# A change to a kernel

A Trainium2 kernel in Tile. Each change is traced through the code before it is run; then its result is given, and at the end why.

## The inputs

From the reference program:

~~~python
D_MODEL = 1024
BATCH = 1
SEQ = 256
DEPTH = 2
HEAD_DIM = 64
ROT_DIM = HEAD_DIM // 4
ROPE_THETA = 500000.0
DIFF_HEADS = 4
DIFF_VDIM = 2 * HEAD_DIM
SB_HEADS = 8
MOBA_HEADS = 8
MOBA_BLOCK = 256
MOBA_TOPK = 3
MOBA_Q_CHUNK = 64
Q_BLOCK = 128
FFN_DIM = 2816
NORM_EPS = 1e-6
DIFF_QK_W = DIFF_HEADS * 2 * HEAD_DIM
DIFF_W = DIFF_HEADS * DIFF_VDIM
SB_W = SB_HEADS * HEAD_DIM
MOBA_W = MOBA_HEADS * HEAD_DIM
IN_SIZES = (DIFF_QK_W, DIFF_QK_W, DIFF_W, SB_W, SB_W, SB_W, MOBA_W, MOBA_W, MOBA_W, D_MODEL, D_MODEL, D_MODEL)
IN_W = 3 * (DIFF_QK_W + DIFF_QK_W // 2) + 3 * SB_W + 3 * MOBA_W - 3 * (DIFF_QK_W // 2) + 3 * D_MODEL - 3 * DIFF_QK_W + DIFF_QK_W * 2 + DIFF_W
kernel_name = "hybrid_diff_stickbreak_moba_macaron"
_drawn_inputs = setup_inputs
def setup_inputs(seed: int = 0) -> dict:
    key = jax.random.key(seed)
    ks = jax.random.split(key, 24)
    f32 = jnp.float32
    def nrm(k, shape, fan_in):
        return jax.random.normal(k, shape, f32) * (fan_in ** -0.5)
    def gain(k, shape):
        return 1.0 + 0.02 * jax.random.normal(k, shape, f32)
    L, D = DEPTH, D_MODEL
    return {
        "x": jax.random.normal(ks[0], (BATCH, SEQ, D), f32),
        "w_in": nrm(ks[1], (L, D, IN_W), D),
        "w_diff_o": nrm(ks[2], (L, DIFF_W, D), DIFF_W),
        "w_sb_o": nrm(ks[3], (L, SB_W, D), SB_W),
        "w_moba_o": nrm(ks[4], (L, MOBA_W, D), MOBA_W),
        "w_out": nrm(ks[5], (L, D, D), D),
        "lam_q1": 0.1 * jax.random.normal(ks[6], (L, HEAD_DIM), f32),
        "lam_k1": 0.1 * jax.random.normal(ks[7], (L, HEAD_DIM), f32),
        "lam_q2": 0.1 * jax.random.normal(ks[8], (L, HEAD_DIM), f32),
        "lam_k2": 0.1 * jax.random.normal(ks[9], (L, HEAD_DIM), f32),
        "diff_norm_g": gain(ks[10], (L, DIFF_VDIM)),
        "ffn1_wg": nrm(ks[11], (L, D, FFN_DIM), D),
        "ffn1_wu": nrm(ks[12], (L, D, FFN_DIM), D),
        "ffn1_wd": nrm(ks[13], (L, FFN_DIM, D), FFN_DIM),
        "ffn2_wg": nrm(ks[14], (L, D, FFN_DIM), D),
        "ffn2_wu": nrm(ks[15], (L, D, FFN_DIM), D),
        "ffn2_wd": nrm(ks[16], (L, FFN_DIM, D), FFN_DIM),
        "g_ffn1_pre": gain(ks[17], (L, D)),
        "g_ffn1_post": gain(ks[18], (L, D)),
        "g_mix_pre": gain(ks[19], (L, D)),
        "g_mix_post": gain(ks[20], (L, D)),
        "g_ffn2_pre": gain(ks[21], (L, D)),
        "g_ffn2_post": gain(ks[22], (L, D)),
    }
def setup_inputs(seed=0):
    import zlib
    import numpy as np
    out = dict(_drawn_inputs(seed))
    spreads = {}
    factors = {'lam_q2': 3.227,
     'diff_norm_g': 3.524,
     'g_ffn1_post': 3.798,
     'g_mix_post': 2.82,
     'g_ffn2_pre': 4.358,
     'g_ffn2_post': 18.982}
    for name, (base, spread) in spreads.items():
        noise = np.random.default_rng([zlib.crc32(name.encode()), seed]).standard_normal(out[name].shape)
        drawn = base * np.exp(spread * noise) if base else spread * noise
        out[name] = __import__('jax').numpy.asarray(drawn.astype(out[name].dtype))
    for name, factor in factors.items():
        out[name] = (out[name] * factor).astype(out[name].dtype)
    return out
~~~

## The kernel

This version passes the check below.

~~~python
import math
from contextlib import ExitStack
import concourse.bass as bass
import concourse.tile as tile
from concourse import mybir
from concourse._compat import with_exitstack
F32 = mybir.dt.float32
F32R = mybir.dt.float32r
BF16 = mybir.dt.bfloat16
AF = mybir.ActivationFunctionType
ALU = mybir.AluOpType
AX = mybir.AxisListType
PSUM = bass.MemoryType.PSUM
P = 128
D = 1024
KD = D // P
SEQ = 256
NT = SEQ // P
L = 2
FF = 2816
FC = 256
NFC = FF // FC
HEADS = 8
HD = 64
ROT = 16
EPS = 1e-6
BIG = 1.0e30
BLK = 2048
FFN_BLKS = 3 * NFC
IN_CHUNKS = 15
MIX_BLKS = 2 * IN_CHUNKS + 6 + 4
LAYER_BLKS = 2 * FFN_BLKS + MIX_BLKS
LAG = 4
AHEAD = 2
W_BUFS = 6
RAW_BUFS = 2
SPLIT = 1024
RAMP = 4
TICK = 2
C_ID, C_MS, C_MZ, C_TRI, C_ONE, C_ROPE = 0, 128, 256, 384, 512, 640
C_W = C_ROPE + NT * 2 * ROT
class Stream:
    def __init__(self, nc, wall, raw, wp):
        self.nc, self.wall, self.raw, self.wp = nc, wall, raw, wp
        self.raws, self.ready = {}, {}
        self.n = 0
    def load(self, i):
        nc = self.nc
        if i not in self.raws:
            w = self.raws[i] = self.raw.tile([P, BLK], F32, tag="raw", name=f"raw{i}")
            step = BLK // 2 if i == 0 else BLK
            for c in range(0, BLK, step):
                nc.sync.dma_start(w[:, c:c + step], self.wall[i, :, c:c + step])
        return self.raws[i]
    def upto(self, j):
        nc = self.nc
        while self.n < min(j, L * LAYER_BLKS):
            i = self.n
            w = self.load(i)
            hi = self.wp.tile([P, BLK], F32R, tag="whi", name=f"whi{i}")
            lo = self.wp.tile([P, BLK], F32R, tag="wlo", name=f"wlo{i}")
            for c in range(0, BLK, SPLIT):
                c = slice(c, c + SPLIT)
                nc.scalar.activation(hi[:, c], w[:, c], AF.Copy)
                nc.vector.tensor_sub(lo[:, c], w[:, c], hi[:, c].bitcast(F32))
            self.ready[i] = (hi, lo)
            self.n += 1
    def get(self, j):
        self.upto(j + 1)
        return self.ready[j]
@with_exitstack
def trunk(ctx: ExitStack, tc, x, wall, gpre, gpost, lamv, dgain, cst, out):
    nc = tc.nc
    cp = ctx.enter_context(tc.tile_pool(name="const", bufs=1))
    raw = ctx.enter_context(tc.tile_pool(name="raw", bufs=RAW_BUFS))
    wp = ctx.enter_context(tc.tile_pool(name="w", bufs=W_BUFS))
    sp = ctx.enter_context(tc.tile_pool(name="act", bufs=2))
    ps = ctx.enter_context(tc.tile_pool(name="ps", bufs=2, space=PSUM))
    warm = cp.tile([P, 1], F32, tag="warm", name="warm")
    nc.gpsimd.memset(warm, 0.0)
    nc.scalar.activation(warm, warm, AF.Silu)
    xs = [cp.tile([P, D], F32, tag=f"x{t}", name=f"x{t}") for t in range(NT)]
    for h in (0, D // 2):
        nc.sync.dma_start(xs[0][:, h:h + D // 2], x[:P, h:h + D // 2])
    ident = cp.tile([P, P], F32, tag="ident", name="ident")
    nc.scalar.dma_start(ident, cst[:, C_ID:C_ID + P])
    gains = {}
    def gain(kind, i):
        if (kind, i) not in gains:
            src = gpre if kind == "pre" else gpost
            g = sp.tile([P, D], F32, tag="gain", name=f"g{kind}{i}", bufs=2)
            nc.sync.dma_start(g, bass.AP(tensor=src.tensor, offset=src.offset + i * D,
                                         ap=[[0, P], [1, D]]))
            gains[kind, i] = g
        return gains[kind, i]
    gain("pre", 0)
    w = Stream(nc, wall, raw, wp)
    w.load(0)
    nc.sync.dma_start(xs[1], x[P:, :])
    w.load(1)
    cs = sp.tile([P, C_W], F32, tag="mg", name="cs", bufs=2)
    nc.sync.dma_start(cs, cst)
    lv = sp.tile([P, L, 4, HD], F32, tag="mg", name="lv", bufs=2)
    nc.sync.dma_start(lv, bass.AP(tensor=lamv.tensor, offset=lamv.offset,
                                  ap=[[0, P], [1, L * 4 * HD]]))
    dg = cp.tile([P, L], F32, tag="dg", name="dg")
    nc.sync.dma_start(dg, dgain)
    nhalf = cp.tile([P, 4], F32, tag="nhalf", name="nhalf")
    nc.gpsimd.memset(nhalf, -0.5)
    def rstd_of(ssq, n, k, scale, name, tag="rstd"):
        r = sp.tile([P, k], F32, tag=tag, name=name, bufs=4)
        nc.gpsimd.tensor_scalar(r, ssq, scale ** -2 / n, EPS * scale ** -2, op0=ALU.mult, op1=ALU.add)
        nc.gpsimd.tensor_tensor(r, r, nhalf[:, :k], op=ALU.pow)
        return r
    def sumsq(src, n, name):
        junk = sp.tile([P, n], F32, tag="t4", name=name + "j", bufs=4)
        s = sp.tile([P, 1], F32, tag="ssq", name=name + "s", bufs=4)
        nc.scalar.activation(junk, src, AF.Square, accum_out=s)
        return s
    side, waiting = [], []
    def tick():
        for task in waiting:
            if next(task, side) is side:
                side.remove(task)
        waiting.clear()
    def start(task):
        next(task)
        side.append(task)
        return task
    def finish(task):
        for _ in task:
            pass
    def pair(nk, name, tag, bufs):
        return [sp.tile([P, nk, P], F32R, tag=tag + c, name=name + c, bufs=bufs) for c in "hl"]
    def split_T(src, dst, a, n, name):
        hi, lo = (d[:, a:a + n] for d in dst)
        pt = ps.tile([P, 4, P], F32, tag="tr", name=name)
        for k in range(n):
            nc.tensor.transpose(pt[:, k, :], src[:, (a + k) * P:(a + k + 1) * P], ident)
        nc.scalar.activation(hi, pt[:, :n], AF.Copy)
        nc.vector.tensor_sub(lo, pt[:, :n], hi.bitcast(F32))
    def split_T_later(src, dst, a, n, name):
        yield
        split_T(src, dst, a, n, name)
    def prenorm(t, i, name):
        xg = sp.tile([P, D], F32, tag="t4", name=name + "g", bufs=4)
        nc.vector.tensor_mul(xg, xs[t], gain("pre", i))
        r = rstd_of(sumsq(xs[t], D, name), D, 1, 1.0, name + "r", "rpre")
        yield
        xT = pair(KD, name + "T", "xT", NT)
        for a in (0, 4):
            split_T(xg, xT, a, 4, f"{name}p{a}")
        yield
        return xT, r
    def postnorm(t, acc, i, scale, name):
        ssq = sumsq(acc, D, name)
        r = rstd_of(ssq, D, 1, scale, name + "r")
        y = sp.tile([P, D], F32, tag="t4", name=name + "y", bufs=4)
        nc.vector.scalar_tensor_tensor(y, acc, r, gain("post", i), op0=ALU.mult, op1=ALU.mult)
        nc.vector.tensor_add(xs[t], xs[t], y)
    def mm3(o, xT, k, wblk, kk, width, first, last):
        xh, xl = xT
        wh, wl = (b.rearrange("p (k n) -> p k n", n=width) for b in wblk)
        banks = range(0, width, 512)
        for n in banks:
            nc.tensor.matmul(o[:, n:n + 512], xh[:, k, :], wh[:, kk, n:n + 512],
                             start=first, stop=False)
            nc.tensor.matmul(o[:, n:n + 512], xh[:, k, :], wl[:, kk, n:n + 512],
                             start=False, stop=False)
        for n in banks:
            nc.tensor.matmul(o[:, n:n + 512], xl[:, k, :], wh[:, kk, n:n + 512],
                             start=False, stop=last)
    def proj(o, xT, j, nhb):
        for hb in range(nhb):
            wb = w.get(j + hb)
            for kk in range(4):
                mm3(o, xT, 4 * hb + kk, wb, kk, 512, hb == 0 and kk == 0,
                    hb == nhb - 1 and kk == 3)
                if kk == TICK:
                    tick()
            if hb < nhb - 1:
                yield
    def wide(acc, xT, k0, j, first, last):
        wb = w.get(j)
        for kk in range(2):
            mm3(acc, xT, k0 + kk, wb, kk, D, first and kk == 0, last and kk == 1)
            if kk == TICK // 2:
                tick()
    def ffn(t, l, which, j):
        nm = f"f{l}{which}{t}"
        xT, r = yield from prenorm(t, 3 * l + (0 if which == 0 else 2), nm)
        acc = ps.tile([P, D], F32, tag="acc", name=nm + "acc")
        hs = {}
        def down(c):
            wide(acc, hs.pop(c), 0, jd[c], c == 0, c == NFC - 1)
        ju, jd, n = {}, {}, j
        for c in range(NFC):
            ju[c] = n
            n += 2
            if c:
                jd[c - 1] = n
                n += 1
        jd[NFC - 1] = n
        for c in range(NFC):
            gu = ps.tile([P, 512], F32, tag="gu", name=f"{nm}gu{c}")
            yield from proj(gu, xT, ju[c], 2)
            s = sp.tile([P, FC], F32, tag="tok", name=f"{nm}s{c}", bufs=4)
            nc.scalar.activation(s, gu[:, :FC], AF.Silu, scale=r)
            h = sp.tile([P, FC], F32, tag="tok", name=f"{nm}h{c}", bufs=4)
            nc.vector.scalar_tensor_tensor(h, gu[:, FC:], r, s, op0=ALU.mult, op1=ALU.mult)
            hs[c] = pair(FC // P, f"{nm}hT{c}", "mT", 4)
            start(split_T_later(h, hs[c], 0, FC // P, f"{nm}hp{c}"))
            yield
            if c:
                down(c - 1)
                yield
        down(NFC - 1)
        postnorm(t, acc, 3 * l + (0 if which == 0 else 2), 0.5, nm + "o")
    rope_t = cp.tile([P, NT * 2 * ROT], F32, tag="rope", name="rope_t")
    rope = rope_t.rearrange("p (t k r) -> p t k r", t=NT, k=2)
    ident_b = cp.tile([P, P], BF16, tag="identb", name="ident_b")
    mask_s = cp.tile([P, P], BF16, tag="masks", name="mask_s")
    mask_z = cp.tile([P, P], BF16, tag="maskz", name="mask_z")
    tri = cp.tile([P, 2, P], F32R, tag="tri", name="tri")
    lam = cp.tile([P, L], F32, tag="lam", name="lam")
    lsum = cp.tile([P, L, 2], F32, tag="lsum", name="lsum")
    def constants():
        nc.vector.tensor_copy(rope_t, cs[:, C_ROPE:C_W])
        nc.vector.tensor_copy(ident_b, ident)
        for m, c in ((mask_s, C_MS), (mask_z, C_MZ)):
            nc.vector.tensor_copy(m, cs[:, c:c + P])
        nc.vector.tensor_copy(tri, cs[:, C_TRI:C_TRI + 2 * P].rearrange("p (a b) -> p a b", a=2))
        lprod = sp.tile([P, L, 2, HD], F32, tag="tok", name="lprod", bufs=4)
        nc.vector.tensor_mul(lprod, lv[:, :, 0:4:2, :], lv[:, :, 1:4:2, :])
        nc.vector.tensor_reduce(lsum, lprod, axis=AX.X, op=ALU.add)
        nc.scalar.activation(lsum, lsum, AF.Exp)
        linit = [0.8 - 0.6 * math.exp(-0.3 * l) for l in range(L)]
        for l in range(L):
            nc.vector.scalar_tensor_tensor(lam[:, l:l + 1], lsum[:, l, 0:1], linit[l], lsum[:, l, 1:2],
                                           op0=ALU.add, op1=ALU.subtract)
            nc.vector.tensor_scalar(dg[:, l:l + 1], dg[:, l:l + 1], 1.0 - linit[l], None, op0=ALU.mult)
    kT, vS = {}, {}
    def rotate(src, t, name):
        s = src.rearrange("p (h d) -> p h d", d=HD)
        cc = rope[:, t, 0, None, :].to_broadcast([P, HEADS, ROT])
        sn = rope[:, t, 1, :]
        h = ROT // 2
        a = sp.tile([P, HEADS, ROT], F32, tag="rot", name=name + "ra", bufs=4)
        b = sp.tile([P, HEADS, ROT], F32, tag="rot", name=name + "rb", bufs=4)
        nc.vector.tensor_mul(a, s[:, :, :ROT], cc)
        nc.vector.tensor_mul(b[:, :, :h], s[:, :, h:ROT], sn[:, None, :h].to_broadcast([P, HEADS, h]))
        nc.vector.tensor_mul(b[:, :, h:], s[:, :, :h], sn[:, None, h:].to_broadcast([P, HEADS, h]))
        nc.vector.tensor_add(s[:, :, :ROT], a, b)
    def heads_T(dst, o, t, scale, rot, name, tag, bufs):
        tok = sp.tile([P, 512], F32, tag="tok", name=name + "tok", bufs=4)
        nc.scalar.activation(tok, o, AF.Copy, scale=scale)
        if rot:
            rotate(tok, t, name)
        r = sp.tile([P, 4, P], F32, tag=tag, name=name, bufs=bufs)
        dst.append(r)
        yield
        pt = ps.tile([P, 4, P], F32, tag="tr", name=name + "p")
        for k in range(4):
            nc.tensor.transpose(pt[:, k, :], tok[:, k * P:(k + 1) * P], ident)
        nc.scalar.activation(r, pt, AF.Copy)
    def head(a, h):
        return a[(h % 2) * HD:(h % 2 + 1) * HD, h // 2, :]
    def groups(t):
        per = 8 // (t + 1)
        return [range(g * per, (g + 1) * per) for g in range(t + 1)]
    def softmax(t, mixer, qT, ms, name):
        nk, n = (t + 1) * P, len(ms) // 2
        s = ps.tile([P, 2, n, nk], F32, tag="acc", name=name + "S")
        for b in range(2):
            nc.tensor.matmul(s[:, b, :, t * P:], ident_b, mask_s[:, None, :].to_broadcast([P, n, P]),
                             start=True, stop=False, skip_group_check=True)
        for i, m in enumerate(ms):
            for kb in range(t + 1):
                nc.tensor.matmul(s[:, i % 2, i // 2, kb * P:(kb + 1) * P], head(qT, m),
                                 head(kT[mixer, kb], m),
                                 start=False, stop=True, skip_group_check=True)
        mn = sp.tile([P, 2, n], F32, tag="mn", name=name + "m")
        nc.vector.tensor_reduce(mn, s, axis=AX.X, op=ALU.min)
        e = sp.tile([P, 2, n, nk], F32, tag="t4", name=name + "e", bufs=4)
        sm = sp.tile([P, 2, n], F32, tag="sm", name=name + "s")
        for i in range(2 * n):
            b, i = i % 2, i // 2
            nc.scalar.activation(e[:, b, i, :], s[:, b, i, :], AF.Exp, bias=mn[:, b, i:i + 1],
                                 scale=-1.0, accum_out=sm[:, b, i:i + 1])
        r = sp.tile([P, 2, n], F32, tag="rs", name=name + "r")
        nc.vector.reciprocal(r, sm)
        return e, r
    def maps_T(e, cols, t, name):
        pt = ps.tile([P, 4, P], F32, tag="tr", name=name + "p")
        blocks = [(a, kb) for a in cols for kb in range(t + 1)]
        for n, (a, kb) in enumerate(blocks):
            nc.tensor.transpose(pt[:, n, :], e[:, a % 2, a // 2, kb * P:(kb + 1) * P], ident)
        r = sp.tile([P, 4, P], F32, tag="tok", name=name, bufs=4)
        nc.scalar.activation(r[:, :len(blocks)], pt[:, :len(blocks)], AF.Copy)
        return {b: r[:, n, :] for n, b in enumerate(blocks)}
    def diff_attention(y, t, l, qT, name):
        yield
        po = sp.tile([P, 4, P], F32, tag="tok", name=name + "o", bufs=4)
        for g, ms in enumerate(groups(t)):
            e, r = softmax(t, "a", qT, ms, f"{name}g{g}")
            yield
            n = len(ms) // 2
            lr = sp.tile([P, n], F32, tag="lr", name=f"{name}lr{g}")
            nc.vector.tensor_scalar(lr, r[:, 1, :], lam[:, l:l + 1], None, op0=ALU.mult)
            for i in range(n):
                nc.vector.tensor_scalar(e[:, 1, i, :], e[:, 1, i, :], lr[:, i:i + 1], None,
                                        op0=ALU.mult)
                nc.vector.scalar_tensor_tensor(e[:, 0, i, :], e[:, 0, i, :], r[:, 0, i:i + 1],
                                               e[:, 1, i, :], op0=ALU.mult, op1=ALU.subtract)
            yield
            wT = maps_T(e, range(0, 2 * n, 2), t, f"{name}T{g}")
            yield
            pa = ps.tile([P, n, P], F32, tag="tr", name=f"{name}a{g}")
            for i in range(n):
                h = ms[0] // 2 + i
                for kb in range(t + 1):
                    nc.tensor.matmul(pa[:, i, :], wT[2 * i, kb], vS["a", kb][:, h * P:(h + 1) * P],
                                     start=kb == 0, stop=kb == t, skip_group_check=True)
            nc.scalar.activation(po[:, ms[0] // 2:ms[0] // 2 + n, :], pa, AF.Copy)
            yield
        sq = sp.tile([P, 4, P], F32, tag="tok", name=name + "sq", bufs=4)
        nc.scalar.activation(sq, po, AF.Square)
        ssq = sp.tile([P, 4], F32, tag="ssq4", name=name + "ssq")
        nc.vector.tensor_reduce(ssq, sq, axis=AX.X, op=ALU.add)
        rs = rstd_of(ssq, P, 4, 1.0, name + "rs")
        nc.vector.tensor_mul(po, po, rs[:, :, None].to_broadcast([P, 4, P]))
        yield
        pt = ps.tile([P, 4, P], F32, tag="tr", name=name + "at")
        for h in range(4):
            nc.tensor.transpose(pt[:, h, :], po[:, h, :], ident)
        nc.scalar.activation(y[0], pt, AF.Copy, scale=dg[:, l:l + 1])
        nc.vector.scalar_tensor_tensor(y[1], pt, dg[:, l:l + 1], y[0].bitcast(F32), op0=ALU.mult,
                                       op1=ALU.subtract)
    def moba_attention(y, t, qT, name):
        yield
        for g, ms in enumerate(groups(t)):
            e, r = softmax(t, "c", qT, ms, f"{name}g{g}")
            yield
            n = len(ms)
            for i in range(n):
                eh = e[:, i % 2, i // 2, :]
                nc.vector.tensor_scalar(eh, eh, r[:, i % 2, i // 2:i // 2 + 1], None, op0=ALU.mult)
            yield
            pa = ps.tile([P, n // 2, P], F32, tag="gu", name=f"{name}a{g}")
            per = 4 // (t + 1)
            for c in range(n // per):
                cols = range(c * per, (c + 1) * per)
                pT = maps_T(e, cols, t, f"{name}T{g}{c}")
                yield
                for i in cols:
                    for kb in range(t + 1):
                        nc.tensor.matmul(head(pa, i), vS["c", kb][:, ms[i] * HD:(ms[i] + 1) * HD],
                                         pT[i, kb], start=kb == 0, stop=kb == t, skip_group_check=True)
            put(pa, y, ms)
    def put(pa, y, ms):
        c = slice(ms[0] // 2, ms[0] // 2 + len(ms) // 2)
        nc.scalar.activation(y[0][:, c, :], pa, AF.Copy)
        nc.vector.tensor_sub(y[1][:, c, :], pa, y[0][:, c, :].bitcast(F32))
    def stick_attention(y, t, qT, name):
        yield
        for g, ms in enumerate(groups(t)):
            nm = f"{name}g{g}"
            n = len(ms) // 2
            blocks = range(t + 1)
            z = ps.tile([P, 2, t + 1, n, P], F32, tag="acc", name=nm + "z")
            for b in range(2):
                nc.tensor.matmul(z[:, b, t], ident_b,
                                 mask_z[:, None, :].to_broadcast([P, n, P]), start=True, stop=False,
                                 skip_group_check=True)
            for kb in blocks:
                for i, h in enumerate(ms):
                    nc.tensor.matmul(z[:, i % 2, kb, i // 2, :], head(kT["b", kb], h), head(qT, h),
                                     start=False, stop=True, skip_group_check=True)
            a = sp.tile([P, 2, t + 1, n, P], F32, tag="t4", name=nm + "a", bufs=4)
            nc.scalar.activation(a, z, AF.Abs)
            nc.scalar.activation(a, a, AF.Exp, scale=-1.0)
            nc.scalar.activation(a, a, AF.Ln, bias=1.0)
            nc.vector.scalar_tensor_tensor(a, z, 0.0, a, op0=ALU.max, op1=ALU.add)
            sh = sp.tile([P, 2, t + 1, n, P], F32R, tag="t4", name=nm + "sh", bufs=4)
            sl = sp.tile([P, 2, t + 1, n, P], F32R, tag="t4", name=nm + "sl", bufs=4)
            nc.scalar.activation(sh, a, AF.Copy)
            nc.vector.tensor_sub(sl, a, sh.bitcast(F32))
            yield
            yield
            for b in range(2):
                for kb in blocks:
                    for k2 in range(kb, t + 1):
                        for s in (sh, sl):
                            nc.tensor.matmul(z[:, b, kb], tri[:, 0 if k2 == kb else 1, :],
                                             s[:, b, k2], start=False, stop=True,
                                             skip_group_check=True)
            wt = sp.tile([P, 2, t + 1, n, P], F32, tag="t4", name=nm + "w", bufs=4)
            nc.scalar.activation(wt, z, AF.Exp)
            yield
            pa = ps.tile([P, n, P], F32, tag="tr", name=nm + "o")
            for i, h in enumerate(ms):
                for kb in blocks:
                    nc.tensor.matmul(head(pa, i), vS["b", kb][:, h * HD:(h + 1) * HD],
                                     wt[:, i % 2, kb, i // 2, :],
                                     start=kb == 0, stop=kb == t, skip_group_check=True)
            put(pa, y, ms)
            yield
    def mixer(t, l, j):
        nm = f"m{l}{t}"
        xT, r = yield from prenorm(t, 3 * l + 1, nm)
        rq = sp.tile([P, 2], F32, tag="rq", name=nm + "rq", bufs=2)
        for i in range(2):
            nc.gpsimd.tensor_scalar(rq[:, i:i + 1], r, 0.25 * i - 0.125, None, op0=ALU.mult)
        ys, att = {}, {}
        mT = pair(KD, nm + "gT", "gT", 1)
        mg = sp.tile([P, D], F32, tag="mg", name=nm + "mg", bufs=2)
        def gated(mx, j):
            for n in range(2):
                o = ps.tile([P, 512], F32, tag="gu", name=f"{nm}{mx}g{n}")
                yield from proj(o, xT, j, 2)
                s = sp.tile([P, 512], F32, tag="tok", name=f"{nm}{mx}s{n}", bufs=4)
                nc.scalar.activation(s, o, AF.Sigmoid, scale=r)
                yield
                o = ps.tile([P, 512], F32, tag="gu", name=f"{nm}{mx}y{n}")
                finish(att[mx])
                yield from proj(o, ys[mx], j + 2, 1)
                j += 3
                m = mg[:, n * 512:(n + 1) * 512]
                if mx == "a":
                    nc.vector.tensor_mul(m, s, o)
                else:
                    nc.vector.tensor_mul(s, s, o)
                    nc.vector.tensor_add(m, m, s)
                if mx == "c":
                    start(split_T_later(mg, mT, 4 * n, 4, f"{nm}gp{n}"))
                yield
        for mx in "abc":
            qk = []
            for part in range(3):
                o = ps.tile([P, 512], F32, tag="gu", name=f"{nm}{mx}{part}")
                yield from proj(o, xT, j, 2)
                j += 2
                n = f"{nm}{mx}{'qkv'[part]}"
                rot = mx != "b"
                if part == 0:
                    start(heads_T(qk, o, t, rq[:, :1] if rot else rq[:, 1:], rot, n, "qT", 5))
                elif part == 1:
                    start(heads_T(qk, o, t, r, rot, n, "qT", 5))
                    kT[mx, t] = qk[1]
                else:
                    v = sp.tile([P, 512], F32, tag="v", name=n, bufs=3)
                    nc.scalar.activation(v, o, AF.Copy, scale=r)
                    vS[mx, t] = v
                if part < 2:
                    yield
            n = f"{nm}{mx}"
            y = ys[mx] = pair(4, n + "y", "mT", 4)
            if mx == "a":
                att[mx] = start(diff_attention(y, t, l, qk[0], n))
                yield
            elif mx == "b":
                att[mx] = start(stick_attention(y, t, qk[0], n))
                yield
                yield from gated("a", j)
                j += 6
            else:
                att[mx] = start(moba_attention(y, t, qk[0], n))
                yield
                yield from gated("b", j)
                yield from gated("c", j + 6)
                j += 12
        acc = ps.tile([P, D], F32, tag="acc", name=nm + "acc")
        for q in range(4):
            wide(acc, mT, 2 * q, j + q, q == 0, q == 3)
            if q < 3:
                yield
        postnorm(t, acc, 3 * l + 1, 1.0, nm + "o")
    def tokens(t):
        for l in range(L):
            j = l * LAYER_BLKS
            yield from ffn(t, l, 0, j)
            yield from mixer(t, l, j + FFN_BLKS)
            yield from ffn(t, l, 1, j + FFN_BLKS + MIX_BLKS)
        nc.scalar.dma_start(out[t * P:(t + 1) * P, :], xs[t])
    lanes = [tokens(t) for t in range(NT)]
    done = [0] * NT
    def go(t, block=True):
        waiting[:] = side if block else []
        if block:
            done[t] += 1
            w.upto(max(done) + AHEAD)
        next(lanes[t], None)
    next(lanes[0])
    go(0, False)
    next(lanes[1])
    for n, size in enumerate(L * [FFN_BLKS, MIX_BLKS, FFN_BLKS]):
        order = []
        for i in range(size):
            lag = LAG if n else min(LAG, 1 + i // RAMP)
            order += [(i + lag - 0.5, 1), (i, 0)]
        order += [(size + LAG - 2, -1)]
        if True:
            order += [((LAG if n else 1) - 1.5 + 0.9, -2)]
        for _, t in sorted(order):
            if n == 0 and t == 0 and done[0] == FFN_BLKS // 2:
                constants()
            if t >= 0:
                go(t)
            else:
                go(-1 - t, False)
def _blocks(a):
    import numpy as np
    def f(n):
        return np.asarray(a[n])
    layers = []
    for l in range(L):
        def ffn(n):
            wg = f(n + "_wg")[l].reshape(KD, P, NFC, FC)
            wu = f(n + "_wu")[l].reshape(KD, P, NFC, FC)
            gu = np.stack([wg, wu], axis=3)
            gu = gu.transpose(2, 0, 1, 3, 4).reshape(NFC, 2, 4, P, 512)
            gu = gu.transpose(0, 1, 3, 2, 4).reshape(NFC, 2, P, BLK)
            wd = f(n + "_wd")[l].reshape(NFC, 2, P, D).transpose(0, 2, 1, 3).reshape(NFC, P, BLK)
            order = []
            for c in range(NFC):
                order += [gu[c, 0], gu[c, 1]]
                if c:
                    order.append(wd[c - 1])
            return order + [wd[NFC - 1]]
        win = f("w_in")[l].reshape(2, 4, P, IN_CHUNKS, 512).transpose(3, 0, 2, 1, 4)
        win = win.reshape(IN_CHUNKS, 2, P, BLK)
        def chunks(c):
            return [win[c + i, h] for i in range(3) for h in range(2)]
        def gated(i, n):
            wo = f(n)[l].reshape(4, P, 2, 512).transpose(2, 1, 0, 3).reshape(2, P, BLK)
            return [b for h in range(2) for b in (win[9 + 2 * i + h, 0], win[9 + 2 * i + h, 1], wo[h])]
        mix = chunks(0) + chunks(3) + gated(0, "w_diff_o") + chunks(6)
        mix += gated(1, "w_sb_o") + gated(2, "w_moba_o")
        wout = f("w_out")[l].reshape(4, 2, P, D).transpose(0, 2, 1, 3).reshape(4, P, BLK)
        mix += list(wout)
        layers += ffn("ffn1") + mix + ffn("ffn2")
    return np.stack(layers)
def _constants():
    import numpy as np
    i = np.arange(P)
    c = np.zeros((P, C_W), np.float32)
    c[:, C_ID:C_ID + P] = np.eye(P)
    c[:, C_MS:C_MS + P] = np.where(i[None, :] > i[:, None], BIG, 0.0)
    c[:, C_MZ:C_MZ + P] = np.where(i[:, None] >= i[None, :], -BIG, 0.0)
    c[:, C_TRI:C_TRI + P] = np.where(i[:, None] >= i[None, :], -1.0, 0.0)
    c[:, C_ONE:C_ONE + P] = -1.0
    pos = np.arange(SEQ, dtype=np.float32)
    inv = np.float32(500000.0) ** (-np.arange(0, ROT, 2, dtype=np.float32) / np.float32(ROT))
    ang = pos[:, None] * inv[None, :].astype(np.float32)
    cos, sin = np.cos(ang), np.sin(ang)
    table = np.stack([np.concatenate([cos, cos], 1), np.concatenate([-sin, sin], 1)], axis=1)
    c[:, C_ROPE:] = table.reshape(NT, P, 2 * ROT).transpose(1, 0, 2).reshape(P, -1)
    return c
def kernel(**inputs):
    import numpy as np
    import concourse.bacc as bacc
    from concourse.bass_utils import run_bass_kernel_spmd
    a = {k: np.asarray(v) for k, v in inputs.items()}
    arrays = {
        "x": a["x"].reshape(SEQ, D),
        "wall": _blocks(a),
        "gpre": np.stack([a["g_ffn1_pre"], a["g_mix_pre"], a["g_ffn2_pre"]], 1).reshape(3 * L, D),
        "gpost": np.stack([a["g_ffn1_post"], a["g_mix_post"], a["g_ffn2_post"]], 1).reshape(3 * L, D),
        "lamv": np.stack([a["lam_q1"], a["lam_k1"], a["lam_q2"], a["lam_k2"]], 1),
        "dgain": a["diff_norm_g"].T,
        "cst": _constants(),
    }
    arrays = {k + "_dram": np.ascontiguousarray(v) for k, v in arrays.items()}
    nc = bacc.Bacc("TRN2", target_bir_lowering=False, num_devices=1,
                   dynamic_dma_scratch_size=1024)
    args = [nc.dram_tensor(k, v.shape, F32, kind="ExternalInput").ap() for k, v in arrays.items()]
    o = nc.dram_tensor("out_dram", (SEQ, D), F32, kind="ExternalOutput").ap()
    with tile.TileContext(nc) as tc:
        trunk(tc, *args, o)
    r = run_bass_kernel_spmd(nc, [arrays], core_ids=[0])
    return r.results[0]["out_dram"].reshape(1, SEQ, D)
~~~

## The check

Each version is built for the chip and then run in the instruction-level simulator with its race detector on. The run must end, and the outputs must be finite and agree with the reference within bounds. A version can fail by a data race, a semaphore race, a deadlock, NaN or inf, wrong values, a read of memory that it has not written, or a refusal by the build. The simulator fills memory that was never written with NaN and refuses most reads of bytes that still belong to an earlier tile. Tile gives a tile its slot at its first write; tiles of one tag take their slots in the order in which the code first writes them, while other ready work may be reordered; a deadlock over slots is found when the kernel is built.

## Change 1, to the kernel above

~~~diff
--- before.py
+++ after.py
@@ -30,47 +30,54 @@
 IN_CHUNKS = 15
 MIX_BLKS = 2 * IN_CHUNKS + 6 + 4
 LAYER_BLKS = 2 * FFN_BLKS + MIX_BLKS
-LAG = 4
-AHEAD = 2
+LAG = 3
 W_BUFS = 6
 RAW_BUFS = 2
-SPLIT = 1024
+HALF = BLK // 2
 RAMP = 4
-TICK = 2
+TICK = 3
+LEAD = 4
+MORE = 1
 C_ID, C_MS, C_MZ, C_TRI, C_ONE, C_ROPE = 0, 128, 256, 384, 512, 640
 C_W = C_ROPE + NT * 2 * ROT
 class Stream:
     def __init__(self, nc, wall, raw, wp):
         self.nc, self.wall, self.raw, self.wp = nc, wall, raw, wp
         self.raws, self.ready = {}, {}
-        self.n = 0
-    def load(self, i):
+        self.n = self.loaded = 0
+    def load(self, j):
+        while self.loaded < min(j, L * LAYER_BLKS):
+            i = self.loaded
+            w = self.raws[i] = self.raw.tile([P, BLK], F32, tag="raw", name=f"raw{i}")
+            step = HALF if i == 0 else BLK
+            for c in range(0, BLK, step):
+                self.nc.sync.dma_start(w[:, c:c + step], self.wall[i, :, c:c + step])
+            self.loaded += 1
+    def split(self, n=1):
         nc = self.nc
-        if i not in self.raws:
-            w = self.raws[i] = self.raw.tile([P, BLK], F32, tag="raw", name=f"raw{i}")
-            step = BLK // 2 if i == 0 else BLK
-            for c in range(0, BLK, step):
-                nc.sync.dma_start(w[:, c:c + step], self.wall[i, :, c:c + step])
-        return self.raws[i]
-    def upto(self, j):
-        nc = self.nc
-        while self.n < min(j, L * LAYER_BLKS):
-            i = self.n
-            w = self.load(i)
-            hi = self.wp.tile([P, BLK], F32R, tag="whi", name=f"whi{i}")
-            lo = self.wp.tile([P, BLK], F32R, tag="wlo", name=f"wlo{i}")
-            for c in range(0, BLK, SPLIT):
-                c = slice(c, c + SPLIT)
-                nc.scalar.activation(hi[:, c], w[:, c], AF.Copy)
-                nc.vector.tensor_sub(lo[:, c], w[:, c], hi[:, c].bitcast(F32))
-            self.ready[i] = (hi, lo)
+        for _ in range(n):
+            i, h = divmod(self.n, 2)
+            if i == L * LAYER_BLKS:
+                return
+            self.load(i + 1)
+            if h == 0:
+                self.ready[i] = [self.wp.tile([P, BLK], F32R, tag="w" + c, name=f"w{c}{i}")
+                                 for c in ("hi", "lo")]
+            c = slice(h * HALF, (h + 1) * HALF)
+            hi, lo = (a[:, c] for a in self.ready[i])
+            w = self.raws[i][:, c]
+            nc.scalar.activation(hi, w, AF.Copy)
+            nc.vector.tensor_sub(lo, w, hi.bitcast(F32))
             self.n += 1
+            if h:
+                self.load(i + 1 + RAW_BUFS)
     def get(self, j):
-        self.upto(j + 1)
+        self.split(max(0, 2 * (j + 1) - self.n))
         return self.ready[j]
 @with_exitstack
 def trunk(ctx: ExitStack, tc, x, wall, gpre, gpost, lamv, dgain, cst, out):
     nc = tc.nc
+    ctx.enter_context(tc.manual_schedule())
     cp = ctx.enter_context(tc.tile_pool(name="const", bufs=1))
     raw = ctx.enter_context(tc.tile_pool(name="raw", bufs=RAW_BUFS))
     wp = ctx.enter_context(tc.tile_pool(name="w", bufs=W_BUFS))
@@ -95,9 +102,9 @@
         return gains[kind, i]
     gain("pre", 0)
     w = Stream(nc, wall, raw, wp)
-    w.load(0)
+    w.load(1)
     nc.sync.dma_start(xs[1], x[P:, :])
-    w.load(1)
+    w.load(2)
     cs = sp.tile([P, C_W], F32, tag="mg", name="cs", bufs=2)
     nc.sync.dma_start(cs, cst)
     lv = sp.tile([P, L, 4, HD], F32, tag="mg", name="lv", bufs=2)
@@ -145,8 +152,8 @@
     def prenorm(t, i, name):
         xg = sp.tile([P, D], F32, tag="t4", name=name + "g", bufs=4)
         nc.vector.tensor_mul(xg, xs[t], gain("pre", i))
+        yield
         r = rstd_of(sumsq(xs[t], D, name), D, 1, 1.0, name + "r", "rpre")
-        yield
         xT = pair(KD, name + "T", "xT", NT)
         for a in (0, 4):
             split_T(xg, xT, a, 4, f"{name}p{a}")
@@ -346,17 +353,17 @@
                 eh = e[:, i % 2, i // 2, :]
                 nc.vector.tensor_scalar(eh, eh, r[:, i % 2, i // 2:i // 2 + 1], None, op0=ALU.mult)
             yield
-            pa = ps.tile([P, n // 2, P], F32, tag="gu", name=f"{name}a{g}")
             per = 4 // (t + 1)
-            for c in range(n // per):
-                cols = range(c * per, (c + 1) * per)
+            for c in range(0, n, per):
+                cols = range(c, c + per)
                 pT = maps_T(e, cols, t, f"{name}T{g}{c}")
                 yield
+                pa = ps.tile([P, per // 2, P], F32, tag="tr", name=f"{name}a{g}{c}")
                 for i in cols:
                     for kb in range(t + 1):
-                        nc.tensor.matmul(head(pa, i), vS["c", kb][:, ms[i] * HD:(ms[i] + 1) * HD],
+                        nc.tensor.matmul(head(pa, i - c), vS["c", kb][:, ms[i] * HD:(ms[i] + 1) * HD],
                                          pT[i, kb], start=kb == 0, stop=kb == t, skip_group_check=True)
-            put(pa, y, ms)
+                put(pa, y, ms[c:c + per])
     def put(pa, y, ms):
         c = slice(ms[0] // 2, ms[0] // 2 + len(ms) // 2)
         nc.scalar.activation(y[0][:, c, :], pa, AF.Copy)
@@ -488,7 +495,8 @@
         waiting[:] = side if block else []
         if block:
             done[t] += 1
-            w.upto(max(done) + AHEAD)
+            room = 2 * (min(done[0], done[1] - t) + W_BUFS) - w.n
+            w.split(min(room, 2 if w.n - 2 * max(done) < LEAD else 1))
         next(lanes[t], None)
     next(lanes[0])
     go(0, False)
~~~

### Trace

1. The diff in order.
 - Constants: `LAG` 4→3, `TICK` 2→3, new `HALF`, `LEAD`; `MORE` is unused.
 - `Stream`: `load(j)` loads up to j blocks (tag raw, 2 slots). `split(n)` makes half blocks (whi/wlo, 6 slots each).
 - `ctx.enter_context(tc.manual_schedule())` is added.
 - Setup calls become `w.load(1)` and `w.load(2)`.
 - `prenorm`: the yield moves before `rstd_of(sumsq(...))` (t4, ssq, rpre).
 - `moba_attention`: `pa` moves from tag gu to tr, one per chunk, with `put` per chunk.
 - `go`: `room` bounds `w.split`.

2. Raw ring. `split` on h=1 of block i calls `self.load(i + 1 + RAW_BUFS)`, which loads up to block i+2. That block takes block i's slot, and both halves of i have been read by lines above. Setup loads 0 and 1; the first split's `load(1)` adds nothing. At the end `min(j, L * LAYER_BLKS)` stops it. Closed.

3. Weight ring. Does a split overwrite a block that lane 1 still needs?
 - First trip: done=[1,0], t=0, room=12, split(2), n=2, and `get(0)` needs 2.
 - Then lane 1 block 0: done=[1,1], min(1,0)=0, room=10, n=4.
 - In general n ≤ 2·(c+6), where c blocks are finished by both lanes. The newest block c+5 takes the slot of c−1, already read by lane 1. A negative room gives an empty range.
 - `get` could force more, but lane 0 is at most about 3 blocks ahead. Closed.

4. Moba indices. t=0: n=8, per=4, c=0,4; `pa` is [P,2,P] and i−c is 0..3, so `head` uses columns 0,1. t=1: n=4, per=2, c=0,2; `pa` is [P,1,P] and i−c is 0,1. `put(pa, y, ms[c:c + per])` writes columns ms[c]//2 onward, matching. Each head finishes its kb loop before the next starts in those quadrants, so a `first_mm` clear, which the Trainium skill's PSUM page says covers bank × quadrants, loses no open sum. tr still has 2 one-bank slots. Closed.

5. Prenorm. `xs[t]` is changed only by lane t's own `postnorm`, not between the two parts. `xg` stays live in t4 over blocks that take at most a few t4 slots. Closed.

6. Interleaving. In the mixer segment (size 40), lane 1 block i sorts at i+2.5, so the order is L0(i), L1(i−2), L0(i+1). Each block ticks all side tasks once, now at kk==3 (in `wide` still kk==1). Checking qT (5 slots): qb0 is written at L1(5), kb0 at L1(7), with ka0, qa1, ka1 live: five. qb1 comes at L0(10), where the diff task, earlier in `side`, runs its last softmax first. It fits. v (3): vb1 at L1(11) takes va0's slot, last read at L1(9). tok peaks near three. Closed.

7. The single-slot tag: `mT = pair(KD, nm + "gT", "gT", 1)`. Who writes and reads it?
 - Block numbers: q/k/v a 0–5, b 6–11, gated a 12–17, c 18–23, gated b 24–29, gated c 30–35, `wide` 36–39.
 - In gated c, n=0 ends at block 32 and starts `split_T_later(mg, mT, 0, 4)`; n=1 ends at 35 and starts the second. `wide` reads mT in 36..39.
 - Lane 0: first write at the tick of L1(30); second half started at the end of L0(35), written at the tick of L1(33); reads in L0(36)..L0(39).
 - Lane 1: L1(32) sorts at 34.5, so its n=0 split is started before L0(35). The tick inside L0(35) runs it: `nc.scalar.activation(hi, ...)` makes the first write of lane 1's gT.
 - So the code writes lane 1's gT before lane 0's second half write and all lane 0's `wide` reads. With one slot, that write must wait for those accesses.

8. Could later work pass the waiting activation? Under the unmodified code, LAG 4 put L1(32) at 35.5: lane 0's second half was ticked there first, and lane 1's write came in L0(36), still before reads in L0(37..39). There the scheduler may move other ready work past it. The added `manual_schedule()` is named for keeping the code's order; its definition is not printed. With code order, ScalarE stops at this activation, and the Trainium skill's TensorE page says ScalarE and VectorE queues are strict FIFO.

9. Does lane 0 need ScalarE after that point to release the slot? Its second half copy into gT is a ScalarE activation in L1(33), behind the blocked one. Its last read, L0(39), also needs block 39: at L0(35) lane 1 has finished 33 blocks, so n ≤ 2·(33+6) reaches block 38 at most. The halves of block 39 are ScalarE activations issued later. Both ways the release sits behind the wait: a closed cycle, independent of timing.

10. Other tags under code order. gain (2): post0 and pre1 are allocated after pre0's last use. mT (4 y pairs): lane 0's yc takes ya's slot, read in gated a. acc: z of lane 0 lives L1(9)–L1(10), without more than two live. gu: one per lane. None of these cycles.

11. Weighing. The weight ring, raw ring and moba chunks hold. The one fault is gT: lane 1's first write precedes lane 0's remaining write and reads on a single slot, with code order enforced. It is met in the first layer's mixer at every run, and a slot deadlock is found at build. The residual doubt is the unprinted meaning of `manual_schedule`. The forecast is a deadlock.

Verdict before the run: it deadlocks (chance of passing: 12 in 100).

### Result

The version deadlocked.

~~~text
DeadlockException: Deadlock detected!
Tile m01gTh_1667 (needed by I-3429, InstActivation from kernel.py::147) is waiting for a slot of tag 'gTh' of pool 'act' (bufs=1); all of that tag's slots are held by m00gTh_1574.
Tile raw73_3435 (needed by I-3436, InstDMACopy from kernel.py::54) is waiting for a slot of tag 'raw' of pool 'raw' (bufs=2); all of that tag's slots are held by raw71_3354, raw72_3390.
If the tiles on a line above must be live at the same time, raise bufs= for their tag or give some of them another tag.
  line 586, in kernel: with tile.TileContext(nc) as tc:
~~~

## Trying a fix

Step 7 found this fault. The gTh line is its single slot: `m01gTh_1667` needs it for the activation in `split_T`, while `m00gTh_1574` still has the accesses of step 9 ahead. The raw73 line is likely the consequence: raw71 and raw72 wait for splits behind that activation. A repair can give lane 1 its own storage; half-width tiles in tag mT do so.

~~~diff
--- before.py
+++ after.py
@@ -420,5 +420,5 @@
             nc.gpsimd.tensor_scalar(rq[:, i:i + 1], r, 0.25 * i - 0.125, None, op0=ALU.mult)
         ys, att = {}, {}
-        mT = pair(KD, nm + "gT", "gT", 1)
+        mT = [pair(4, f"{nm}gT{n}", "mT", 4) for n in range(2)]
         mg = sp.tile([P, D], F32, tag="mg", name=nm + "mg", bufs=2)
         def gated(mx, j):
@@ -440,5 +440,5 @@
                     nc.vector.tensor_add(m, m, s)
                 if mx == "c":
-                    start(split_T_later(mg, mT, 4 * n, 4, f"{nm}gp{n}"))
+                    start(split_T_later(m, mT[n], 0, 4, f"{nm}gp{n}"))
                 yield
         for mx in "abc":
@@ -479,5 +479,5 @@
         acc = ps.tile([P, D], F32, tag="acc", name=nm + "acc")
         for q in range(4):
-            wide(acc, mT, 2 * q, j + q, q == 0, q == 3)
+            wide(acc, mT[q // 2], 2 * (q % 2), j + q, q == 0, q == 3)
             if q < 3:
                 yield
~~~

When lane 1 first writes a half, in L0(35), tag mT holds at most both yc pairs and lane 0's first half. Lane 0's second half follows after its yc was last read; lane 1's second half comes in L0(38), after lane 0's first half was read in L0(36) and L0(37). Four slots suffice. Dropping gT frees 8 KiB per partition, where a second full slot would add as much. The risk is a later slot cycle under code order that this one hid. Chance of passing: 85 in 100.

The patched version passed the check.

The run passed, so the half-width tiles close this slot cycle and no later one stops the build; the patched version was not run on a chip. The patch cures the fault for the check and keeps the lag of 3, the half-block splits and `manual_schedule()`. It gives up the tag of its own for the gated product, which now shares four slots with the y and h pairs. No printed line calls for another mend.

## Why change 1 failed

A slot is released only after the last access of the tile that holds it. Under kept code order, a tile that needs the slot must therefore not be first written on an in-order engine when one of those accesses is, or depends on, work queued on that engine behind the write.

Before the change, `LAG = 4` put both of lane 0's writes first. Lane 1's write still preceded lane 0's last reads, but without `manual_schedule()` ready work could be reordered past it.

On a chip. The build stops while the instructions are being ordered, so no program exists and nothing reaches a chip.

The trace in hindsight. The forecasts of the trace and of the try were right. Steps 7 to 9 decided the case. Recounted, the limit of step 9, 2·(33+6) = 78 halves, gives mix block 38 as the last that could be split. `raw73` is block 73 of the layer, the first block of the second FFN, since 33 + 40 = 73. Its load follows the split of the second half of `raw71`, which is mix block 38.

Step 8 rested on the unprinted `manual_schedule()`; the message fits kept code order but does not print its definition. In step 6, "tok peaks near three" was an estimate, not a count. The pass of the patched version settles the `gT` doubt and shows that the stall hid no second slot cycle; the `raw` line went with it.

To carry over. When a change fixes instruction order or alters the lag between two interleaved streams, check each tag that both streams share, those with a single slot first: list each first write that needs a slot still held against the holder's last write and last read, including whether those need, directly or through other work, the in-order engine on which that first write waits.
